# A change to a kernel

A Trainium2 kernel in Tile. Each change is traced through the code before it is run; then its result is given, and at the end why.

## The inputs

From the reference program:

~~~python
D_MODEL = 2048
BATCH = 1
SEQ = 512
DEPTH = 1
HEAD_DIM = 128
N_HEADS = D_MODEL // HEAD_DIM
N_FOX_HEADS = N_HEADS // 2
N_NSA_HEADS = N_HEADS - N_FOX_HEADS
NSA_GROUP = 4
NSA_KV_HEADS = N_NSA_HEADS // NSA_GROUP
D_MIX = (N_FOX_HEADS + N_NSA_HEADS) * HEAD_DIM
CMP_BLOCK = 32
CMP_STRIDE = 16
SLC_BLOCK = 64
SLC_TOPK = 16
WINDOW = 512
Q_BLOCK = 128
D_FF = -(-8 * D_MODEL // (3 * 256)) * 256
RMS_EPS = 1e-6
NEG_INF = -1e30
FORCE_SCORE = 1e9
FOX_W = N_FOX_HEADS * HEAD_DIM
NSA_W = N_NSA_HEADS * HEAD_DIM
KV_W = NSA_KV_HEADS * HEAD_DIM
IN_SPLITS = (FOX_W, FOX_W, FOX_W, N_FOX_HEADS, NSA_W, KV_W, KV_W, KV_W, KV_W, KV_W, KV_W, 3 * N_NSA_HEADS)
IN_WIDTH = sum(IN_SPLITS)
kernel_name = "hybrid_fox_nsa_parallel_heads"
_drawn_inputs = setup_inputs
def setup_inputs(seed: int = 0) -> dict:
    key = jax.random.key(seed)
    ks = jax.random.split(key, 20)
    f32 = jnp.float32
    nrm = lambda k, shape, s: jax.random.normal(k, shape, f32) * s
    gain = lambda k, shape: 1.0 + 0.02 * jax.random.normal(k, shape, f32)
    L = DEPTH
    return {
        "x": nrm(ks[0], (BATCH, SEQ, D_MODEL), 1.0),
        "attn_norm": gain(ks[1], (L, D_MODEL)),
        "w_in": nrm(ks[2], (L, D_MODEL, IN_WIDTH), D_MODEL ** -0.5),
        "fox_forget_bias": 3.0 + 0.5 * jax.random.normal(ks[3], (L, N_FOX_HEADS), f32),
        "fox_q_norm": gain(ks[4], (L, HEAD_DIM)),
        "fox_k_norm": gain(ks[5], (L, HEAD_DIM)),
        "nsa_q_norm": gain(ks[6], (L, HEAD_DIM)),
        "cmp_k_norm": gain(ks[7], (L, HEAD_DIM)),
        "slc_k_norm": gain(ks[8], (L, HEAD_DIM)),
        "win_k_norm": gain(ks[9], (L, HEAD_DIM)),
        "cmp_pos_k": nrm(ks[10], (L, CMP_BLOCK, HEAD_DIM), 0.02),
        "cmp_pos_v": nrm(ks[11], (L, CMP_BLOCK, HEAD_DIM), 0.02),
        "cmp_w_k": nrm(ks[12], (L, CMP_BLOCK, HEAD_DIM, HEAD_DIM), (CMP_BLOCK * HEAD_DIM) ** -0.5),
        "cmp_w_v": nrm(ks[13], (L, CMP_BLOCK, HEAD_DIM, HEAD_DIM), (CMP_BLOCK * HEAD_DIM) ** -0.5),
        "w_out": nrm(ks[14], (L, D_MIX, D_MODEL), D_MIX ** -0.5),
        "ffn_norm": gain(ks[15], (L, D_MODEL)),
        "w_gate": nrm(ks[16], (L, D_MODEL, D_FF), D_MODEL ** -0.5),
        "w_up": nrm(ks[17], (L, D_MODEL, D_FF), D_MODEL ** -0.5),
        "w_down": nrm(ks[18], (L, D_FF, D_MODEL), D_FF ** -0.5),
    }
def setup_inputs(seed=0):
    import zlib
    import numpy as np
    out = dict(_drawn_inputs(seed))
    spreads = {}
    factors = {'attn_norm': 4.775,
     'fox_q_norm': 8.0,
     'fox_k_norm': 8.0,
     'nsa_q_norm': 8.0,
     'cmp_k_norm': 8.0,
     'slc_k_norm': 8.0,
     'win_k_norm': 8.0,
     'cmp_pos_k': 31.684,
     'cmp_pos_v': 25.34,
     'ffn_norm': 3.953}
    for name, (base, spread) in spreads.items():
        noise = np.random.default_rng([zlib.crc32(name.encode()), seed]).standard_normal(out[name].shape)
        drawn = base * np.exp(spread * noise) if base else spread * noise
        out[name] = __import__('jax').numpy.asarray(drawn.astype(out[name].dtype))
    for name, factor in factors.items():
        out[name] = (out[name] * factor).astype(out[name].dtype)
    return out
~~~

## The kernel

This version passes the check below. Parts that the changes do not touch are left out, as marked.

~~~python
import itertools
from contextlib import ExitStack
import concourse.bass as bass
import concourse.tile as tile
from concourse import mybir
from concourse._compat import with_exitstack
from concourse.masks import make_identity
F32 = mybir.dt.float32
FR = mybir.dt.float32r
AF = mybir.ActivationFunctionType
OP = mybir.AluOpType
AX = mybir.AxisListType
PSUM = bass.MemoryType.PSUM
PACE = mybir.DependencyInfo(mybir.DependencyClass.Sync, mybir.DependencyReason.DATA)
P = 128
D = 2048
T = 512
NK = D // P
HD = 128
NH = 8
NB = T // P
DFF = 5632
NF = DFF // P
NJ = NF // 2
NG = 4
HALF = 8
SCALE = HD ** -0.5
EPS = 1e-6
BIG = 1e30
FAR = 1e33
V_FQ, V_FK, V_NQ, V_CK, V_SK, V_WK = range(6)
V_AN = 6
V_FN = V_AN + NK
V_PK = V_FN + NK
V_PV = V_PK + 32
V_N = V_PV + 32
POFF = (0, 128, 384, 768)
TOFF = (0, 512, 1024, 896)
PROD = ((1, 2, 0, 0), (6, 1, 1, 0), (0, 0, 2, 0), (5, 5, 0, 1), (3, 4, 1, 1), (4, 3, 2, 1), (2, 6, 3, 0))
FORM = 2 * 7 * 256
OFF_BIG = (0,) * 16
OFF_FORM = 48
LAG = 7
KV = 2 * 512 + 64
WARM = 9
SHIFT = 8
VOFF = 48
DOWN1 = ((2, 2, 0, 0), (0, 0, 0, 1), (1, 3, 1, 0), (3, 1, 1, 1))
DOWN2 = ((2, 2, 1, 0), (0, 1, 0, 0), (1, 0, 0, 1))
UNITS = 2 * NJ
SEVEN = range(2, 5)
SOME = ((1, 2, 0, 0), (0, 0, 2, 0), (2, 6, 3, 0))
OTHERS = ((4, 3, 2, 1), (5, 5, 0, 1), (6, 1, 1, 0), (3, 4, 1, 1))
@with_exitstack
def hybrid_layer(ctx: ExitStack, tc: tile.TileContext, xT, vec, ffb, wfg, wfirst, win, cmpw, wout, wos, wgu, wdn, out):
    nc = tc.nc
    pinned = [False]
    def pin(ins):
        return tc.keep_in_program_order(ins) if pinned[0] else ins
    def tt(*args, op):
        return pin(nc.vector.tensor_tensor(*args, op=op))
    def act(*args, **kw):
        return pin(nc.scalar.activation(*args, **kw))
    def load(dst, src):
        d = nc.sync.dma_start(dst, src)
        return tc.keep_in_program_order(d) if pinned[0] == "all" else d
    pers = ctx.enter_context(tc.tile_pool(name="pers", bufs=1))
    att = ctx.enter_context(ExitStack())
    ctx.enter_context(tc.tile_pool(name="pad", bufs=1, side="right")).tile([P, 112], F32, name="pad")
    wst_ = ctx.enter_context(ExitStack())
    wpl = wst_.enter_context(tc.tile_pool(name="wpl", bufs=1, side="right"))
    oxp = att.enter_context(tc.tile_pool(name="oxp", bufs=1))
    att2 = ctx.enter_context(ExitStack())
    ap_ = att2.enter_context(tc.tile_pool(name="att", bufs=1))
    ps = ctx.enter_context(tc.tile_pool(name="ps", bufs=1, space=PSUM))
    nc.scalar.preload_act_table_set("natural_log_exp_and_others")
    vt = pers.tile([P, V_N], F32, name="vt")
    bigm = pers.tile([P, 16 * 2 * T + 128], FR, name="bigm")
    def big(i):
        at = i * 2 * T + OFF_BIG[i]
        return bigm[:, at:at + 2 * T].rearrange("p (s t) -> p s t", s=2)
    dr = ctx.enter_context(tc.tile_pool(name="dr", bufs=1, space=bass.MemoryType.DRAM))
    wsum = [dr.tile([P, 2, T], F32, name=f"wsum{u}") for u in range(UNITS)]
    def weight_sums():
        for u0 in range(0, UNITS, 2):
            for u in (u0, u0 + 1):
                for i in range(2):
                    yield wsum[u][:, i], wdn[u, :, i * T:(i + 1) * T], {}
            for u in (u0, u0 + 1):
                for i in range(2):
                    yield wsum[u][:, i], wdn[u, :, 3 * T:], {"accum_op": OP.add}
    wsums = weight_sums()
    def sum_weights(after, steps=None):
        step = next(wsums if steps is None else steps, None)
        if step is not None:
            d = nc.gpsimd.dma_start(step[0], step[1], **step[2])
            tc.add_manual_dep(d.ins, after.ins.name, PACE)
    osum = [[dr.tile([P, 2, T], F32, name=f"osum{p}{t}") for t in range(4)] for p in range(len(SEVEN))]
    def out_weight_sums():
        for p, s in enumerate(osum):
            def raw(f, i):
                return wos[p, f, :, i * T:(i + 1) * T]
            for t, f in enumerate((0, 1, 1, 2)):
# ... lines 104 to 112 left out
    def ftile(name):
        return pers.tile([P, T], F32, tag="f", name=name, bufs=4)
    def split(dst, src, scale=None, neg=None):
        if scale is None:
            h = act(dst[:, 0], src, AF.Copy)
            tt(dst[:, 1], src, dst[:, 0].bitcast(F32), op=OP.subtract)
            return h
        else:
            nc.scalar.activation(dst[:, 0], src, AF.Copy, scale=scale)
            nc.vector.scalar_tensor_tensor(dst[:, 1], src, scale, dst[:, 0].bitcast(F32),
                                           op0=OP.mult, op1=OP.subtract)
    def cut(m, at, n):
        return m[:, at:at + n]
    def split2(dst, src, scale=None):
        if scale is None:
            h = act(dst[0], src, AF.Copy)
            tt(dst[1], src, dst[0].bitcast(F32), op=OP.subtract)
        else:
            h = act(dst[0], src, AF.Copy, scale=scale)
            nc.vector.scalar_tensor_tensor(dst[1], src, scale, dst[0].bitcast(F32), op0=OP.mult, op1=OP.subtract)
        return h
    def parts_tile(name):
        return wpl.tile([P, 2 * HALF * P + P], FR, tag="wp", name=name, bufs=2)
    def load_w(src, name, off=0):
        n = src.shape[-1]
        st = wpl.tile([P, HALF * P], F32, tag="ws", name=f"ws_{name}", bufs=3)
# ... lines 139 to 150 left out
    def mm3(o, lh, ll, rh, rl, start, stop):
        nc.tensor.matmul(o, lh, rh, start=start, stop=False)
        nc.tensor.matmul(o, lh, rl, start=False, stop=False)
        nc.tensor.matmul(o, ll, rh, start=False, stop=stop)
    POST = "post"
    late = [iter(())]
    def stagger(*gens):
        for g in gens:
            for i, mark in enumerate(g):
                if mark is POST:
                    run(late[0])
                    late[0] = g
                    break
                if i >= LAG and i % 2 == 0:
                    next(late[0], None)
                yield
    def run(steps):
        for _ in steps:
            pass
    def weave(main, side, n, m, d=0, r=0):
        done = 0
        for i, _ in enumerate(main):
            while done * (n - d) < (i + 1 - d) * (m - r) and next(side, side) is not side:
                done += 1
        run(side)
    def gemm_steps(o, srcs, mov, name):
        k = 0
        for j, src in enumerate(srcs):
            wp = load_w(src, f"{name}_{j}")
            for kk in range(src.shape[-1] // P):
                s = slice(kk * P, (kk + 1) * P)
                mm3(o, wp[0][:, s], wp[1][:, s], mov[k][:, 0, :], mov[k][:, 1, :],
                    k == 0, k == len(mov) - 1)
                k += 1
                yield
        assert k == len(mov)
    nc.scalar.dma_start(vt, vec)
    def v1(i):
        return vt[:, i:i + 1]
    ident = pers.tile([P, P], F32, name="ident")
# ... lines 191 to 193 left out
    ones = pers.tile([P, P], FR, name="ones")
    nc.vector.tensor_copy(ones, onesf)
    def rsqrt(dst, src, n, tmp, whole=True):
        nc.scalar.activation(dst, src, AF.Ln, scale=1.0 / n, bias=EPS)
        nc.scalar.activation(dst, dst, AF.Exp, scale=-0.5)
        nc.scalar.activation(tmp, dst, AF.Square)
        nc.vector.scalar_tensor_tensor(tmp, src, n * EPS, tmp, op0=OP.add, op1=OP.mult)
        if whole:
            nc.vector.tensor_scalar(tmp, tmp, -0.5 / n, 1.5, op0=OP.mult, op1=OP.add)
            nc.vector.tensor_tensor(dst, dst, tmp, op=OP.mult)
        else:
            nc.vector.scalar_tensor_tensor(dst, tmp, -3.0 * n, dst, op0=OP.add, op1=OP.mult)
    def colsum(o, src, fr):
        split2(fr, src)
        nc.tensor.matmul(o, ones, fr[0], start=True, stop=False)
        nc.tensor.matmul(o, ones, fr[1], start=False, stop=True)
    def loose(name, shape=(P, T)):
        return oxp.tile(list(shape), FR, tag="ox", name=name, bufs=16)
    xg = []
    acc = pers.tile([P, T], F32, name="acc")
    rstd = pers.tile([P, T], F32, name="rstd")
    def row_rstd(name):
        o = ps.tile([P, T], F32, tag="m", name=f"ps_{name}")
        colsum(o, acc, [loose(f"fr_{name}{p}") for p in range(2)])
        rsqrt(rstd, o, float(D), ftile(f"tmp_{name}"))
    E = ap_.tile([P, T], F32, tag="ck", name="E", bufs=2)
    nc.gpsimd.iota(E, pattern=[[-1, T]], base=384, channel_multiplier=1, allow_small_or_imprecise_dtypes=True)
    nc.gpsimd.affine_select(E, E, pattern=[[-1, T]], compare_op=OP.is_ge, fill=FAR, base=384, channel_multiplier=1)
    dc = ap_.tile([P, NB, 32], F32, name="dc")
    nc.gpsimd.iota(dc, pattern=[[P, NB], [-16, 32]], base=-31, channel_multiplier=1, allow_small_or_imprecise_dtypes=True)
    mc = ap_.tile([P, NB, 32], F32, name="mc")
    nc.vector.tensor_scalar(mc, dc, 0.0, None, op0=OP.is_ge)
    nc.gpsimd.affine_select(dc, dc, pattern=[[P, NB], [-16, 32]], compare_op=OP.is_ge, fill=FAR, base=-31, channel_multiplier=1)
    gains = ap_.tile([P, 6], F32, name="gains")
# ... lines 228 to 230 left out
    def gain(i):
        return gains[:, i:i + 1]
    rowsf = ftile("rowsf")[:, :64]
    nc.vector.tensor_tensor(rowsf, ident[:, :64], ident[:, 64:], op=OP.add)
    rows = ap_.tile([P, 64], FR, name="rows")
    nc.vector.tensor_tensor(rows, rowsf, rowsf[:, 31:32].to_broadcast([P, 64]), op=OP.add)
    rows3 = ap_.tile([P, 2, 3, 32], FR, name="rows3")
    for n in range(3):
        nc.vector.tensor_copy(rows3[:, :, n], rows.bitcast(F32).rearrange("p (g c) -> p g c", g=2))
    rcol = ap_.tile([P, NB], F32, name="rcol")
    tf = ap_.tile([P, NB, 32], F32, name="tf")
    nproj = [0]
    def scaled(z, name, early=False):
        t = oxp.tile([P, T], F32, tag="ox", name=f"t_{name}", bufs=16) if early else ftile(f"t_{name}")
        if early:
            b, c = [x.rearrange("p (n l) -> p n l", l=16) for x in (z, rstd)]
            nc.vector.tensor_tensor(t.rearrange("p (l n) -> p n l", l=16), b, c, op=OP.mult)
        else:
            nc.vector.tensor_tensor(t, z, rstd, op=OP.mult)
        return t
    def proj(name):
        z = ps.tile([P, T], F32, tag="g", name=f"ps_{name}", bufs=2)
        i = nproj[0]
        nproj[0] += 1
        yield from gemm_steps(z, [win[i, 0], win[i, 1]], xg, name)
        return scaled(z, name)
    live = {}
# ... lines 258 to 260 left out
    def normed(name, gain, tag, bufs=5):
# ... lines 262 to 265 left out
        sb = ap_.tile([P, T], F32, tag="sb", name=f"sb_{name}")
# ... lines 267 to 270 left out
        fr = ap_.tile([P, T], FR, tag="fr", name=f"fr_{name}")
        o = ps.tile([P, T], F32, tag="m", name=f"ss_{name}")
# ... lines 273 to 284 left out
        else:
            r = ap_.tile([P, KV], FR, tag=tag, name=name, bufs=bufs)
# ... lines 287 to 294 left out
        live[name] = r
    def values(pair, gcols=None):
        if gcols is None:
            z = [ps.tile([P, T], F32, tag="g", name=f"ps_{pair[0]}{b}", bufs=2) for b in range(2)]
            z = [z[t // 2][:, t % 2 * 2 * HD:(t % 2 + 1) * 2 * HD] for t in range(NB)]
        else:
            z = [ps.tile([P, T], F32, tag=tag, name=f"ps_{pair[0]}{t}", bufs=n)
# ... lines 302 to 304 left out
        for c in range(4):
# ... lines 306 to 311 left out
            else:
                st = wpl.tile([P, HALF * P], F32, tag="ws", name=f"ws_{name}", bufs=3)
# ... lines 314 to 327 left out
            for b in range(2):
# ... lines 329 to 337 left out
                if c == 3:
                    r = ap_.tile([P, KV], FR, tag="kv", name=f"{pair[0]}{b}", bufs=5)[:, :2 * T].rearrange("p (s t) -> p s t", s=2)
# ... lines 340 to 348 left out
        for n, name in enumerate(pair):
            def part(p, j, n=n, r=[live[pair[0], b] for b in range(2)]):
                return cut(r[j // 2][:, p], (2 * (j % 2) + n) * HD, HD)
            live[name] = part
    class Branch:
        def __init__(self, name, q, k, v, nbs, gcol, apart=False, first_keys=None):
            self.kc = None
            self.name, self.q, self.k, self.v, self.nbs, self.gcol, self.apart = name, q, k, v, nbs, gcol, apart
            self.first_keys = first_keys
        def scores(self):
            name, q, k = self.name, self.q, self.k
            self.p = p = ap_.tile([P, 1280], F32, tag="p", name=f"p_{name}", bufs=2)
            st = ap_.tile([P, 3, NB], F32, tag="st", name=f"st_{name}", bufs=4)
            for i in reversed(range(NB)):
                n = P * (i + 1)
                b = ps.tile([P, T], F32, tag="s", name=f"s_{name}{i}", bufs=2)
# ... lines 365 to 400 left out
        def transposes(self):
            name, p = self.name, self.p
            self.pt = {}
            if not self.apart:
                pt = ap_.tile([P, 2, 1280], FR, tag="pt", name=f"pt_{name}")
            for js in ((0,), (1, 3), (2,)):
                b = ps.tile([P, T], F32, tag="t", name=f"pT_{name}{js[0]}", bufs=2)
# ... lines 408 to 426 left out
        def pv(self, o, start, stop):
            v, pt = self.v, self.pt
            for n, j in enumerate((0, 1, 3, 2)):
                mm3(o[:, j * P:], v(0, j), v(1, j), *pt[j],
                    start and n == 0, stop and n == NB - 1)
                yield
    oT = {}
    def keep(h, o):
        oT[h] = oxp.tile([P, T], F32, tag="ox", name=f"o{h}", bufs=16)
        nc.scalar.activation(oT[h], o, AF.Copy)
    def windows(which, pos):
        for half in range(2):
            if half == 0:
                xb = qq.rearrange("p i s t -> p (i s t)")
            else:
                xb = ap_.tile([P, 2, 1280], FR, tag="pt", name=f"xb_{which}").rearrange("p s t -> p (s t)")
# ... lines 443 to 457 left out
    def compress(which):
        z = ps.tile([P, T], F32, tag="s", name=f"z_{which}", bufs=2)[:, :2 * P].rearrange("p (a c) -> p a c", a=2)
        wi = 0 if which == "kc" else 4
        for b in range(8):
            st = oxp.tile([P, T], F32, tag="ox", name=f"ws_{which}{b}", bufs=16)
            nc.sync.dma_start(st, cmpw[wi + b // 2, :, b % 2 * T:(b % 2 + 1) * T])
            wp = ap_.tile([P, KV], FR, tag="kv", name=f"wp_{which}{b}", bufs=5)[:, :2 * T].rearrange("p (s t) -> p s t", s=2)
# ... lines 465 to 472 left out
        zs = ap_.tile([P, 2, 2 * P], FR, tag="nb", name=f"zs_{which}", bufs=2)
# ... lines 474 to 476 left out
        r = ps.tile([P, T], F32, tag="t", name=f"zr_{which}", bufs=2)
        r, by = ([r[:64, :P]], [rows]) if which == "kc" else (
            [r[:96, g * P:(g + 1) * P] for g in range(2)], [rows3[:, g].rearrange("p n c -> p (n c)") for g in range(2)])
# ... lines 480 to 483 left out
        if which == "kc":
            zks = ftile("zks")[:64, :P]
            ss = ap_.tile([64, 4], F32, name="ss")
# ... lines 487 to 490 left out
            zkT = ps.tile([P, 64], F32, tag="t", name="zkT", bufs=2)
# ... lines 492 to 498 left out
    def compressed(h, pc, o):
# ... lines 500 to 502 left out
        t = ap_.tile([P, NB, 32], F32, tag="ct", name=f"ct{h}", bufs=1)
        st = ap_.tile([P, 3, NB], F32, tag="st", name=f"stc{h}", bufs=4)
# ... lines 505 to 517 left out
        b = ps.tile([P, T], F32, tag="t", name=f"pcT{h}", bufs=2)
# ... lines 519 to 526 left out
    qq = ap_.tile([P, 2, 2, T], FR, name="qq")
    gate = ap_.tile([P, NB, 24], F32, name="gate")
    cumd = dr.tile([NH, T], F32, name="cumd")
    ncq = ap_.tile([P, NB, NH], F32, name="ncq")
    Kc1 = ap_.tile([P, 64], FR, name="Kc1")
    Vc = [ap_.tile([96, P], FR, name=f"Vc{g}") for g in range(2)]
    tokens = {}
    def gates():
        bf = ap_.tile([P, NH], F32, name="bf")
# ... lines 536 to 539 left out
        lf = oxp.tile([P, T], F32, tag="ox", name="lf", bufs=16)[:, :3 * NB * NH].rearrange("p (n i h) -> p n i h", n=3, i=NB)
# ... lines 541 to 547 left out
        tri = ap_.tile([P, T], FR, tag="fr", name="tri")
# ... lines 549 to 554 left out
        cu = ps.tile([P, T], F32, tag="m", name="ps_cum")
# ... lines 556 to 564 left out
        tq = ps.tile([P, NB, NH], F32, tag="t", name="ps_cq", bufs=2)
# ... lines 566 to 568 left out
    def nsa(h):
        g = h // 4
        q = live.pop(f"qn{h}")
        nb = ap_.tile([P, T], F32, tag="nb", name=f"nb{h}", bufs=2)
        nc.gpsimd.tensor_scalar(nb, E, 2.0 ** -(h + 1), 0.0, op0=OP.mult, op1=OP.add)
        o = ps.tile([P, T], F32, tag="o", name=f"on{h}")
# ... lines 575 to 577 left out
        pc = ap_.tile([P, NB, 96], F32, name="pc")
# ... lines 579 to 588 left out
    def fox(h):
        q, k = [live.pop(f"{m}f{h}") for m in "qk"]
        ck = ap_.tile([P, T], F32, tag="ck", name=f"ckb{h}", bufs=2)
        nc.sync.dma_start(ck, cumd[h:h + 1].to_broadcast([P, T]))
        yield
        def nbs(i):
            n = P * (i + 1)
            nb = ap_.tile([P, T], F32, tag="nb", name=f"nbf{h}{i}", bufs=2)
            nc.gpsimd.tensor_scalar(nb[:, :n], ck[:, :n], ncq[:, i, h:h + 1], 1.0, op0=OP.add, op1=OP.mult)
            nc.gpsimd.affine_select(nb[:, n - P:n], nb[:, n - P:n], pattern=[[-1, P]], compare_op=OP.is_ge,
                                    fill=BIG, base=0, channel_multiplier=1)
            return nb[:, :n]
# ... lines 601 to 603 left out
        yield from f.transposes()
        f.v = live.pop(f"vf{h}")
        o = ps.tile([P, T], F32, tag="o", name=f"of{h}")
        yield from f.pv(o, True, True)
        keep(h, o)
    def chain(*gens):
        for g in gens:
            yield from g
    def nsa_q(h):
        return normed(f"qn{h}", gain(V_NQ), "q", 2)
    warm = ps.tile([P, T], F32, tag="g", name="ps_warm", bufs=2)
    for _ in range(WARM):
        nc.tensor.matmul(warm[:, :P], onesf, onesf, start=True, stop=True)
    first = [ps.tile([P, T], F32, tag=tag, name=f"ps_first{i}", bufs=n)
             for i, (tag, n) in enumerate((("s", 2), ("s", 2), ("t", 2), ("t", 2)))]
    for k in range(NK):
        xs = oxp.tile([P, T], F32, tag="ox", name=f"x_{k}", bufs=16)
        nc.sync.dma_start(xs, xT[k])
        ws = oxp.tile([P, T], F32, tag="ox", name=f"w0_{k}", bufs=16)
# ... lines 623 to 625 left out
        if k == 0:
            nc.vector.tensor_copy(wp[:, 0], ws)
            w_done = nc.scalar.activation(t[:, 0], xs, AF.Copy, scale=v1(V_AN))
            nc.vector.tensor_tensor(wp[:, 1], ws, wp[:, 0].bitcast(F32), op=OP.subtract)
            nc.vector.scalar_tensor_tensor(t[:, 1], xs, v1(V_AN), t[:, 0].bitcast(F32), op0=OP.mult, op1=OP.subtract)
# ... lines 631 to 641 left out
        if k == 0:
            tc.add_manual_dep(nc.scalar.activation(acc, xs, AF.Square).ins, w_done.ins.name, PACE)
        else:
            sq = ftile(f"sq{k}")
            nc.scalar.activation(sq, xs, AF.Square)
            nc.vector.tensor_tensor(acc, acc, sq, op=OP.add)
        xg.append(t)
    gcols = oxp.tile([P, T], F32, tag="ox", name="gcols", bufs=16).rearrange("p (k c) -> p k c", c=32)
    nc.sync.dma_start(gcols.rearrange("p k c -> p (k c)"), wfg)
# ... lines 651 to 653 left out
    def unload():
        for j, which in enumerate(("kc", "vc")):
            tokens[which] = []
            for g in range(2):
                tokens[which].append(scaled(first[2 * j + g], f"{which}{g}", True))
                yield
        tr = ps.tile([P, NB, NH], F32, tag="t", name="ps_rT", bufs=2)
        for i in range(NB):
            nc.tensor.transpose(tr[:, i, :], rstd[:NH, i * P:(i + 1) * P], ident[:NH, :NH])
        nc.vector.tensor_copy(rcol, tr[:, :, 0])
        yield
    N, NS, F, FS = 18, 25, 53, 13
# ... lines 666 to 669 left out
    def qf(h):
        return normed(f"qf{h}", gain(V_FQ), "q", 2)
    def kf(h):
        return normed(f"kf{h}", gain(V_FK), "kv", 5)
    def vf(h):
        return values((f"vf{h}", f"vf{h + 1}"))
# ... lines 676 to 689 left out
    last = fox(NH - 1)
    for i, _ in enumerate(stagger(vf(NH - 2))):
        if i in (0, 2, 4, 8, 10, 14):
            next(side)
            if i == 4:
                early = live["scaled"]
        if 18 <= i < 28 and i % 2 == 0:
            next(last)
    run(side)
# ... lines 699 to 702 left out
    for i, h in enumerate(order[:-1]):
        t = big(i)
        tc.add_manual_dep(split(t, oT[h]).ins, (early if i < 5 else scores_done).ins.name, PACE)
        om.append(t)
    run(last)
    t = big(NK - 1)
    split(t, oT[NH - 1])
    om.append(t)
    paced[0] = False
    att2.close()
    x1d = [dr.tile([P, T], F32, name=f"x1d{n}") for n in range(NK)]
    ad = [dr.tile([P, 7, 256], F32, name=f"ad{j}") for j in range(NJ)]
    fop = ctx.enter_context(ExitStack())
    fo = fop.enter_context(tc.tile_pool(name="fo", bufs=1))
    osums_a = fo.tile([P, HALF, 2, 4, 256], FR, name="osums_a")
    def activation_sums(u):
        a, b = [oT[n].rearrange("p (h t) -> p h t", h=2) for n in (NH + u, u)]
        if u % 2 == 0:
            f = fo.tile([P, 2 * T], F32, tag="ft", name=f"ft{u}").rearrange("p (f t) -> p f t", f=4)
            f = [f[:, 0:2], f[:, 2:4]]
        else:
            f = [oxp.tile([P, T], F32, tag="ox", name=f"ft{u}{i}", bufs=16).rearrange("p (f t) -> p f t", f=2) for i in range(2)]
        tt(f[0][:, 0], a[:, 1], a[:, 0], op=OP.subtract)
        tt(f[0][:, 1], a[:, 1], b[:, 1], op=OP.subtract)
        tt(f[1][:, 0], f[0][:, 1], a[:, 0], op=OP.subtract)
        split2([osums_a[:, u, p, 0:2] for p in range(2)], f[0])
        yield
        tt(f[1][:, 1], f[1][:, 0], b[:, 0], op=OP.add)
        split2([osums_a[:, u, p, 2:4] for p in range(2)], f[1])
        yield
    def form_sums(raw):
        tt(raw[:, 3:5], raw[:, 7:8].to_broadcast([P, 2, 256]), raw[:, 0:3:2], op=OP.subtract)
        tt(raw[:, 5], raw[:, 4], raw[:, 0], op=OP.subtract)
        tt(raw[:, 6], raw[:, 5], raw[:, 1], op=OP.add)
    def form_parts(pair, raw):
        split(forms[pair].rearrange("p s f t -> p s (f t)"), raw[:, 0:7].rearrange("p f t -> p (f t)"))
    def raw_forms(n, t):
        pair, second = n % HALF, n // HALF
        if not second:
            live["raw"] = ffp.tile([P, 8, 256], F32, tag="r", name=f"raw{pair}", bufs=2)
        raw = live["raw"]
        act(raw[:, 1:3] if second else raw[:, 0:8:7], t.rearrange("p (h t) -> p h t", h=2), AF.Copy, scale=v1(V_FN + n))
    def x1_steps(n, z, place=None, formed=False):
        xr = ftile(f"xr{n}") if place is None else oxp.tile([P, T], F32, tag="ox", name=f"xr{n}", bufs=16)
        load(xr, xT[n])
        t = ftile(f"x1_{n}") if place is None else place
        yield
        tt(t, z[0], xr, op=OP.add)
        pin(nc.scalar.dma_start(x1d[n], t)) if n == NK - 1 else nc.gpsimd.dma_start(x1d[n], t)
        yield
        if formed:
            raw_forms(n, t)
        sq = xr
        act(sq, t, AF.Square)
        if formed:
            yield
        if n == 0:
            pin(nc.vector.tensor_copy(acc, sq))
        else:
            tt(acc, acc, sq, op=OP.add)
        yield
    def form_again(pair):
        for n in (pair, pair + HALF):
            t = ftile(f"x1r_{n}")
            nc.gpsimd.dma_start(t, x1d[n])
            raw_forms(n, t)
        raw = live["raw"]
        form_sums(raw)
        yield raw
        form_parts(pair, raw)
        yield
    def halves(x):
        return x.rearrange("p (h t) -> p h t", h=2)
    def both(x):
        return x[:, None].to_broadcast([P, 2, 256])
    def put_together(q, c, e):
        s1, v = e[:, 0:256], e[:, 256:512]
        u = c[0][:, 256:512]
        act(s1, q[2][:, 0:256], AF.Copy)
        tt(halves(c[0]), halves(q[0]), both(s1), op=OP.add)
        tt(v, q[2][:, 256:512], u, op=OP.subtract)
        yield
        tt(halves(c[1]), halves(q[1]), both(v), op=OP.add)
        tt(u, u, q[1][:, 256:512], op=OP.subtract)
        yield
        tt(u, q[3][:, 0:256], u, op=OP.add)
    BUFS = {"s": 2, "t": 2, "g": 2, "o": 1, "m": 1}
    def bank(n, tag):
        return ps.tile([P, T], F32, tag=tag, name=f"po{n}", bufs=BUFS[tag])
    def two_tiles(z, j):
        st = wpl.tile([P, HALF * P], F32, tag="ws", name=f"ws_o0_{j}", bufs=3)
        for i in range(2):
            load(st[:, i * T:(i + 1) * T], wout[i * HALF, j // 2][:, j % 2 * T:(j % 2 + 1) * T])
        wp = parts_tile(f"wp_o0_{j}")
        wp = [cut(wp, at, HALF * P) for at in (0, HALF * P)]
        act(wp[0], st, AF.Copy)
        yield
        tt(wp[1], st, wp[0].bitcast(F32), op=OP.subtract)
        yield
        for kk in range(4):
            k = 4 * j + kk
            for i in range(2):
                c = slice(i * T + kk * P, i * T + (kk + 1) * P)
                mm3(z[i], wp[0][:, c], wp[1][:, c], om[k][:, 0, :], om[k][:, 1, :], k == 0, k == NK - 1)
    def parts_apart(src, name, off):
        st = wpl.tile([P, HALF * P], F32, tag="ws", name=f"ws_{name}", bufs=3)
        load(st, src)
        wp = parts_tile(f"wp_{name}")
        wp = [cut(wp, at + off, HALF * P) for at in (0, HALF * P)]
        act(wp[0], st, AF.Copy)
        yield
        tt(wp[1], st, wp[0].bitcast(F32), op=OP.subtract)
        yield
        return wp
    def one_tile(n, z, j):
        wp = yield from parts_apart(wout[n, j], f"o{n}_{j}", 0)
        if z[0] is None:
            z[0] = bank(n, z[1])
        for kk in range(HALF):
            k = HALF * j + kk
            c = slice(kk * P, (kk + 1) * P)
            mm3(z[0], wp[0][:, c], wp[1][:, c], om[k][:, 0, :], om[k][:, 1, :], k == 0, k == NK - 1)
    def one_of_seven(p, q, prod):
        fa, fb, b, h = prod
        src = wos[p, fb] if fb < 3 else osum[p][fb - 3].rearrange("p i c -> p (i c)")
        w = yield from parts_apart(src, f"o7_{p}_{fb}", VOFF - (SHIFT if fa == 1 else 0))
        if not q:
            q += [bank(f"{p}_{i}", tag) for i, tag in enumerate(("ttom", "ssgg")[p % 2])]
        for wp in range(2):
            for u in range(HALF):
                if fa < 3:
                    m, at = om[u + HALF * (fa > 0)], 256 * (fa == 2)
                    a = [m[:, xp, at:at + 256] for xp in range(2)]
                else:
                    a = [osums_a[:, u, xp, fa - 3] for xp in range(2)]
                for xp in range(2 - wp):
                    nc.tensor.matmul(q[b][:, h * 256:(h + 1) * 256], w[wp][:, u * P:(u + 1) * P], a[xp],
                                     start=(h == 0 and u == 0 and wp == 0 and xp == 0),
                                     stop=(u == HALF - 1 and wp == 1), skip_group_check=True)
    front, behind = {}, {}
    pieces = []
    def put(where, at, g):
        where.setdefault(at, []).append(g)
    both_z = [bank(n, "s") for n in (0, HALF)]
    pieces += [two_tiles(both_z, j) for j in range(4)]
    for i, n in enumerate((0, HALF)):
        g = x1_steps(n, both_z[i:])
        put(behind, 1, g)
        put(front, 3, g)
        put(behind, 3, g)
    for n, at in ((1, 4), (1 + HALF, 6)):
        z = [None, "g"]
        pieces += [one_tile(n, z, j) for j in range(2)]
        g = x1_steps(n, z)
        put(behind, at - 1, g)
        put(front, at + 1, g)
        put(behind, at + 1, g)
    sums_a = itertools.chain(*(activation_sums(u) for u in range(HALF)))
    for at, n in ((0, 2), (1, 2), (2, 2), (3, 1), (4, 2), (5, 2), (6, 2), (8, 1), (9, 1), (10, 1)):
        for _ in range(n):
            put(behind, at, sums_a)
    qs = [[] for _ in SEVEN]
    some = [[one_of_seven(p, q, prod) for prod in SOME] for p, q in enumerate(qs)]
    others = [[one_of_seven(p, q, prod) for prod in OTHERS] for p, q in enumerate(qs)]
    order7 = [some[0], some[1], others[0], others[1]]
    for p in range(2, len(SEVEN)):
        order7 += [some[p], others[p]]
    def seven_out(p):
        n = SEVEN[p]
        c = [oxp.tile([P, T], F32, tag="ox", name=f"c7_{n}{i}", bufs=16) for i in range(2)]
        xs = [x1_steps(n + HALF * i, c[i:], c[i]) for i in range(2)]
        for x in xs:
            next(x)
        yield
        steps = put_together(qs[p], c, ftile(f"e7_{n}"))
        next(steps)
        yield
        next(steps)
        yield
        run(steps)
        next(xs[0])
        yield
        next(xs[1])
        yield
        next(xs[0])
        yield
        next(xs[1])
        yield
    for g in order7:
        at = len(pieces)
        pieces += g
        if g in others:
            p = others.index(g)
            o = seven_out(p)
            put(behind, at - 2, o)
            put(behind, at + 1, o)
            put(front, at + 3, o)
            for d in (3, 4, 5, 6):
                put(behind, at + (d if p < len(SEVEN) - 1 else 3), o)
    n7 = len(pieces)
    again = [form_again(pair) for pair in range(HALF - 1)]
    for i, n in enumerate((5, 5 + HALF, 6, 6 + HALF, 7, 7 + HALF)):
        z = [None, "s" if i < 2 else "g"]
        pieces += [one_tile(n, z, j) for j in range(2)]
        def tail(n=n, z=z):
            x = x1_steps(n, z, formed=(n % HALF == 7))
            if n == 7 + HALF:
                live["x1s"] = x
            next(x)
            yield
            next(x)
            yield
            if n == 7:
                next(x)
                live["raw7"] = live["raw"]
            next(x)
            yield
        g = tail()
        at = n7 + 2 * i
        put(behind, at, g)
        if n != 7 + HALF:
            put(front, at + 1, g)
            put(behind, at + 1, g)
    for i, g in enumerate(again):
        put(behind, n7 + i + (1 if i < 6 else 2), g)
        if i < 6:
            put(behind, n7 + i + 2, g)
    for piece in pieces[:2]:
        for _ in range(2):
            next(piece)
    pinned[0] = "compute"
    for c, piece in enumerate(pieces):
        run(piece)
        work = behind.pop(c, [])
        if c in front:
            for g in front.pop(c):
                next(g, None)
            n = 0
# ... lines 941 to 948 left out
            next(piece)
        for g in work[n:]:
            next(g, None)
        if c == n7 - 1:
            fop.close()
            att.close()
            ffp = ctx.enter_context(tc.tile_pool(name="ffp", bufs=1, reuse_waits="tile"))
            forma = ffp.tile([P, 2 * FORM + OFF_FORM], FR, tag="fa", name="forma", bufs=1)
            formx = ffp.tile([P, 2 * FORM], FR, name="formx")
            formy = [ffp.tile([P, FORM], FR, tag=f"fy{i}", name=f"formy{i}", bufs=1) for i in range(2)]
            where = [(forma, OFF_FORM), (forma, FORM + OFF_FORM)]
            where += [(formx, i * FORM) for i in range(2)] + [(m, 0) for m in formy]
            where += [(bigm, OFF_FORM), (bigm, 3 * FORM + 128 + OFF_FORM)]
            forms = [cut(m, at, FORM).rearrange("p (s f t) -> p s f t", s=2, f=7) for m, at in where]
    assert not front and not behind
    pinned[0] = "all"
    live["raw"], x1s = live["raw7"], live["x1s"]
    wst_.close()
    fpl = ctx.enter_context(tc.tile_pool(name="fpl", bufs=1, side="right", reuse_waits="tile"))
    cb = fpl.tile([P, 4, T], F32, name="cb")
    ca = fpl.tile([P, 4, T], F32, name="ca")
    fpl.tile([P, 256], F32, name="gap")
    cc = fpl.tile([P, 2, T], F32, name="cc")
    cslots = [ca[:, 0:2], ca[:, 2:4], cc]
    asum = cb.rearrange("p a t -> p (a t)").rearrange("p (f t) -> p f t", f=8)
    def ctile():
        cslots.append(cslots.pop(0))
        return cslots[-1]
    raws = {}
    ORDER = list(range(2 * NJ * NG))
    ORDER[-2:] = ORDER[:-3:-1]
    def fetch(i):
        if i >= 2 * NJ * NG:
            return
        if i in (1, 4):
            r = (asum if i == 1 else ca.rearrange("p a t -> p (a t)").rearrange("p (f t) -> p f t", f=8))
        else:
            pool, tag, bufs = (fpl, "r0", 1) if i == 0 or i % 3 == 2 else (ffp, "r", 2)
            r = pool.tile([P, 8, 256], F32, tag=tag, name=f"r{i}", bufs=bufs)
        raws[i] = r
        load(r[:, 0:4].rearrange("p f c -> p (f c)"), wgu[i // NG % 2, i // NG // 2, ORDER[i] % NG])
    def sums(i):
        r = raws[i]
        tt(r[:, 4:6], r[:, 1:3], r[:, 0:1].to_broadcast([P, 2, 256]), op=OP.add)
        tt(r[:, 6], r[:, 4], r[:, 2], op=OP.add)
        tt(r[:, 7], r[:, 6], r[:, 3], op=OP.add)
    def part_steps(i):
        r = raws.pop(i)
        n = FORM // 2
        dst = [cut(bigm, FORM * (1 + i % 2) + 128 + at, n) for at in (0, n + (SHIFT if i == 1 or i % 48 == 7 else 0))]
        src = r[:, 1:8].rearrange("p f c -> p (f c)")
        split_w[i] = [x.rearrange("p (f c) -> p f c", f=7) for x in dst]
        h = act(dst[0], src, AF.Copy)
        for _ in range(2 if i % 40 == 20 else 1):
            sum_weights(h)
        yield
        tt(dst[1], src, dst[0].bitcast(F32), op=OP.subtract)
    def parts(i):
        run(part_steps(i))
    def evict(q, name):
        c = ctile()
        live[name] = c
        yield from put_together(q, [c[:, 0], c[:, 1]], ftile(f"e_{name}"))
    fr2 = big(15)
    def row_rstd2(os):
        tmp = ftile("tmp_r2")
        for h, o in enumerate(os):
            c = slice(h * 256, (h + 1) * 256)
            for hl in range(2):
                nc.tensor.matmul(o, ones, fr2[:, hl, c], start=False, stop=(hl == 1), skip_group_check=True)
            rsqrt(rstd[:, c], o, float(D), tmp[:, c])
    def gate_out(j, q):
        yield from evict(q, f"g{j}")
        g = live[f"g{j}"]
        tt(g, g, rstd[:, None, :].to_broadcast([P, 2, T]), op=OP.mult)
        yield
        act(g, g, AF.Silu)
        yield
    def up_out(j, q):
        yield from evict(q, f"u{j}")
        g, u = live.pop(f"g{j}"), live.pop(f"u{j}")
        tt(asum[:, 0:6:5], u[:, :, 0:256], g[:, :, 0:256], op=OP.mult)
        yield
        tt(asum[:, 1:7:5], u[:, :, 256:512], g[:, :, 256:512], op=OP.mult)
        tt(asum[:, 2:4], asum[:, 0:1].to_broadcast([P, 2, 256]), asum[:, 1:6:4], op=OP.subtract)
        tt(asum[:, 7], asum[:, 3], asum[:, 1], op=OP.subtract)
        tt(asum[:, 4], asum[:, 7], asum[:, 6], op=OP.add)
        yield
        pin(nc.scalar.dma_start(ad[j], asum[:, 1:8]))
    WAT = [(formx, 80)] + [(bigm, i * 32 * P) for i in range(3)]
    AAT = [(formx, 33 * P), (bigm, 96 * P + OFF_FORM), (bigm, 112 * P + OFF_FORM)]
    FREE = 13
    RING = [(fpl, "r0", 1), (ffp, "r", 2), (ffp, "r", 2)]
    raww, rawa, ahead = {}, {}, {}
    turn = [0, 0]
    def fetch2(dst, src):
        d = nc.sync.dma_start(dst, src)
        tc.keep_in_program_order(d)
        return d
    def t2(j):
        m, at = (live["fa"], j - 8) if 8 <= j < 16 else (live["fy"][j > 6], j if j < 7 else max(0, j - 15))
        return cut(m, at * T, T)
    def pass_of(i):
        return i // (2 * NJ), i // NJ % 2, i % NJ
    def load_w(i):
        p, second, j = pass_of(i)
        u = p * NJ + j
        if not second and j < 2:
            r = cut(live["fa"], 4 * j * T, 4 * T)
        else:
            pool, tag, bufs = RING[turn[0] % 3]
            turn[0] += 1
            r = pool.tile([P, 4 * T], F32, tag=tag, name=f"wd{i}", bufs=bufs)
# ... lines 1062 to 1069 left out
    def load_a(i):
        second, j = pass_of(i)[1:]
        at = (8 + 2 * (turn[1] % 3)) * T
        turn[1] += 1
        rawa[i] = cut(live["fa"], at, (3 if second else 4) * 256)
        d = fetch2(rawa[i], ad[j][:, 4:7] if second else ad[j][:, 0:4])
        if i == 2:
            tc.add_manual_dep(d.ins, live["w0"].ins.name, PACE)
    def keep_t2(i):
        r = raww.pop(i)
        tt(t2(i % NJ), r[:, T:2 * T], r[:, 2 * T:3 * T], op=OP.add)
    def splits(i):
# ... lines 1082 to 1085 left out
        if n_late >= 0:
            if n_late == 0:
                live["late"] = ffp.tile([P, FORM], FR, tag="fy0", name="wlate", bufs=1)
            w_at = [(live["late"], 80), *(WAT[(3 * NJ + FREE + n) % 4] for n in range(4))][n_late % 5]
            a_at = [(bigm, 3 * 2 * T + OFF_FORM), *(AAT[(3 * NJ + FREE + n) % 3] for n in range(3))][n_late % 4]
        m, at = w_at
        w = [cut(m, at + h * (n * T + (SHIFT if i % 24 == 0 else 0)), n * T) for h in range(2)]
        m, at = a_at
        step = 8 * T if n_late >= 0 and n_late % 4 == 0 else n * 256
        a = [cut(m, at + h * step, n * 256) for h in range(2)]
        if second:
            r, t = raww.pop(i), t2(j)
            tt(r[:, T:2 * T], r[:, :T], t, op=OP.add)
        if i < 4 * NJ - 1:
            split2(a, rawa.pop(i))
        if second:
            split2([x[:, 2 * T:] for x in w], t)
            split2([x[:, :2 * T] for x in w], r[:, :2 * T])
        else:
            live.setdefault("w0", split2(w, raww[i]))
        if i == 4 * NJ - 1:
            split2(a, rawa.pop(i))
        return [[x.rearrange("p (f c) -> p f c", f=n) for x in y] for y in (w, a)]
    SETS = (("s", "s", "t", "o"), ("g", "g", "m", "t"))
    LAST = 2 * NJ * NG - 1
# ... lines 1111 to 1114 left out
    sums(0)
    next(again[6])
    parts(0)
    sums(1)
# ... lines 1119 to 1125 left out
    for j in range(NJ):
        for which in range(2):
            q = [ps.tile([P, T], F32, tag=tag, name=f"q{which}{j}_{i}", bufs=BUFS[tag])
                 for i, tag in enumerate(SETS[which])]
            for g in range(NG):
                i = (2 * j + which) * NG + g
# ... lines 1132 to 1138 left out
                if i == LAST - 2:
                    live["fa"] = ffp.tile([P, 2 * FORM + OFF_FORM], F32, tag="fa", name="rawm", bufs=1)
                    for n in range(2):
                        load_a(n)
                        run(load_w(n))
                w = split_w.pop(i)
                for wp in range(2):
                    for kk in range(2):
                        k = 2 * (ORDER[i] % NG) + kk
                        a = forms[k]
                        cs = slice(kk * P, (kk + 1) * P)
                        for fa, fb, b, h in PROD:
                            o = q[b][:, h * 256:(h + 1) * 256]
                            for xp in range(2 - wp):
                                nc.tensor.matmul(o, w[wp][:, fb, cs], a[:, xp, fa],
                                                 start=(k == 0 and h == 0 and wp == 0 and xp == 0),
                                                 stop=(g == NG - 1 and kk == 1 and wp == 1), skip_group_check=True)
                if i == 0:
# ... lines 1157 to 1175 left out
    live["fy"] = [ffp.tile([P, FORM], F32, tag=f"fy{i}", name=f"t2m{i}", bufs=1) for i in range(2)]
    def banks(name, tags):
        return [ps.tile([P, T], F32, tag=tag, name=f"{name}_{i}", bufs=BUFS[tag]) for i, tag in enumerate(tags)]
    kept = [cb, ca]
    def keep1(q, b):
        act(kept[0][:, q], b[0], AF.Copy)
        tt(halves(kept[1][:, q]), halves(b[1]), both(kept[0][:, q, :256]), op=OP.add)
    def fold_early(q):
        y = [k[:, q] for k in kept]
        tt(halves(y[1]), halves(y[1]), both(y[0][:, 256:]), op=OP.subtract)
        yield
        tt(y[0][:, :256], y[0][:, :256], y[1][:, :256], op=OP.subtract)
        yield
        for i in range(2):
            tt(y[i], y[i], rstd, op=OP.mult)
            pin(nc.gpsimd.dma_start(y[i], x1d[8 + 2 * q + i], accum_op=OP.add))
            yield
    def finish_late(q, b):
# ... lines 1194 to 1198 left out
        def residual(i):
            pin(nc.gpsimd.dma_start(acc, x1d[2 * q + i]))
        def put(i):
            tt(y[i], y[i], acc, op=OP.add)
            pin(nc.gpsimd.dma_start(out[2 * q + i], y[i]))
        residual(1)
        tt(s4, s4, y[0][:, 256:], op=OP.add)
        tt(halves(y[1]), halves(y[1]), both(s4), op=OP.subtract)
        yield
        tt(y[0][:, :256], y[0][:, :256], y[1][:, :256], op=OP.subtract)
        tt(y[0], y[0], s62, op=OP.add)
        yield
        tt(y[1], y[1], rstd, op=OP.mult)
# ... lines 1212 to 1214 left out
        tt(y[0], y[0], rstd, op=OP.mult)
# ... lines 1216 to 1223 left out
        tt(y[1], y[1], t4, op=OP.subtract)
# ... lines 1225 to 1227 left out
        tt(t62, b[0], rstd, op=OP.mult)
        tt(y[0], y[0], t62, op=OP.add)
        fetch2(out[n], y[0])
        yield
    TAGS = ("ss", "to", "gg", "mt")
# ... lines 1233 to 1238 left out
        def got(j):
            i = ps_ * NJ + j
            if i not in ahead:
                load_a(i)
                run(load_w(i))
                ahead[i] = splits(i)
                if not second:
                    keep_t2(i)
            return j, *ahead.pop(i)
# ... lines 1248 to 1280 left out
        def last(q):
            if not second:
                keep1(q, b[q])
                if p:
                    ends.append(fold_early(q))
            elif p:
                next(live.setdefault(f"end{q}", finish(q, b[q])))
            else:
                ends.append(finish_late(q, b[q]))
                next(ends[-1])
# ... lines 1291 to 1300 left out
def _tiles(w, np):
    k, n = w.shape
    w = w.reshape(2, k // (2 * P), P, n // P, P)
    return np.ascontiguousarray(w.transpose(3, 0, 2, 1, 4)).reshape(n // P, 2, P, -1)
def _blocks(w, np):
    w = w.reshape(2, NG, 2, P, -1, 2, P)
    w = np.stack([w[0, ..., 1, :], w[0, ..., 0, :], w[1, ..., 1, :], w[1, ..., 0, :]])
    return np.ascontiguousarray(w.transpose(4, 1, 3, 0, 2, 5)).reshape(-1, NG, P, 4 * 2 * P)
def kernel(x, attn_norm, w_in, fox_forget_bias, fox_q_norm, fox_k_norm, nsa_q_norm, cmp_k_norm, slc_k_norm,
# ... lines 1310 to 1313 left out
    def f(a):
        return np.asarray(a)[0]
    wi = f(w_in)
    cut = {}
    at = 0
# ... lines 1319 to 1362 left out
    args = [nc.dram_tensor(n, a.shape, mybir.dt.from_np(a.dtype), kind="ExternalInput").ap()
            for n, a in arrays.items()]
    args.append(nc.dram_tensor("out", (NK, P, T), F32, kind="ExternalOutput").ap())
# ... lines 1366 to 1371 left out
~~~

## The check

Each version is built for the chip and then run in the instruction-level simulator with its race detector on. The run must end, and the outputs must be finite and agree with the reference within bounds. A version can fail by a data race, a semaphore race, a deadlock, NaN or inf, wrong values, a read of memory that it has not written, or a refusal by the build. The simulator fills memory that was never written with NaN and refuses most reads of bytes that still belong to an earlier tile. Tile gives a tile its slot at its first write; tiles of one tag take their slots in the order in which the code first writes them, while other ready work may be reordered; a deadlock over slots is found when the kernel is built. The race detector takes semaphore waits and drains, with what follows from them, as order. Queue order serves between TensorE's matmuls and transposes, except in the row-tile case below; on another engine it does not order a compute instruction's write after an earlier compute instruction's read, whatever the distance. It also counts as data races, when nothing orders them, two engines on one PSUM bank and 32-partition quadrant, reads included; two matmuls from different row tiles of one tiling mode into one bank and quadrant; and two Pool instructions in which different Q7 cores both read or both write the same 16 partitions, the cores being counted from each operand's start partition. A wait on an engine's compute instruction covers its earlier compute instructions. Most reads of SBUF or PSUM bytes last written under another tensor's name are refused, padding included.

## Change 1, to the kernel above

~~~diff
--- before.py
+++ after.py
@@ -762,14 +762,22 @@
             tt(acc, acc, sq, op=OP.add)
         yield
     def form_again(pair):
-        for n in (pair, pair + HALF):
-            t = ftile(f"x1r_{n}")
-            nc.gpsimd.dma_start(t, x1d[n])
-            raw_forms(n, t)
+        ts = [ftile(f"x1r_{n}") for n in (pair, pair + HALF)]
+        for i, t in enumerate(ts):
+            nc.gpsimd.dma_start(t, x1d[pair + HALF * i])
+        yield
+        for i, t in enumerate(ts):
+            raw_forms(pair + HALF * i, t)
         raw = live["raw"]
         form_sums(raw)
-        yield raw
-        form_parts(pair, raw)
+        dst = forms[pair].rearrange("p s f t -> p s (f t)")
+        src = raw[:, 0:7].rearrange("p f t -> p (f t)")
+        if pair < 6:
+            act(dst[:, 0], src, AF.Copy)
+        yield
+        if pair == 6:
+            act(dst[:, 0], src, AF.Copy)
+        tt(dst[:, 1], src, dst[:, 0].bitcast(F32), op=OP.subtract)
         yield
     def halves(x):
         return x.rearrange("p (h t) -> p h t", h=2)
@@ -839,7 +847,7 @@
                     nc.tensor.matmul(q[b][:, h * 256:(h + 1) * 256], w[wp][:, u * P:(u + 1) * P], a[xp],
                                      start=(h == 0 and u == 0 and wp == 0 and xp == 0),
                                      stop=(u == HALF - 1 and wp == 1), skip_group_check=True)
-    front, behind = {}, {}
+    loads, front, behind = {}, {}, {}
     pieces = []
     def put(where, at, g):
         where.setdefault(at, []).append(g)
@@ -847,14 +855,14 @@
     pieces += [two_tiles(both_z, j) for j in range(4)]
     for i, n in enumerate((0, HALF)):
         g = x1_steps(n, both_z[i:])
-        put(behind, 1, g)
+        put(loads, 1, g)
         put(front, 3, g)
         put(behind, 3, g)
     for n, at in ((1, 4), (1 + HALF, 6)):
         z = [None, "g"]
         pieces += [one_tile(n, z, j) for j in range(2)]
         g = x1_steps(n, z)
-        put(behind, at - 1, g)
+        put(loads, at - 1, g)
         put(front, at + 1, g)
         put(behind, at + 1, g)
     sums_a = itertools.chain(*(activation_sums(u) for u in range(HALF)))
@@ -894,7 +902,7 @@
         if g in others:
             p = others.index(g)
             o = seven_out(p)
-            put(behind, at - 2, o)
+            put(loads, at - 2, o)
             put(behind, at + 1, o)
             put(front, at + 3, o)
             for d in (3, 4, 5, 6):
@@ -919,14 +927,15 @@
             yield
         g = tail()
         at = n7 + 2 * i
-        put(behind, at, g)
+        put(loads, at, g)
         if n != 7 + HALF:
             put(front, at + 1, g)
             put(behind, at + 1, g)
-    for i, g in enumerate(again):
-        put(behind, n7 + i + (1 if i < 6 else 2), g)
-        if i < 6:
-            put(behind, n7 + i + 2, g)
+    for g, at in zip(again, (0, 1, 3, 4, 6, 7, 9)):
+        put(loads, n7 + at - 1, g)
+        behind.setdefault(n7 + at, []).append(g)
+        if at < 9:
+            behind.setdefault(n7 + at + 1, []).insert(0, g)
     for piece in pieces[:2]:
         for _ in range(2):
             next(piece)
@@ -949,6 +958,8 @@
             next(piece)
         for g in work[n:]:
             next(g, None)
+        for g in loads.pop(c, ()):
+            next(g)
         if c == n7 - 1:
             fop.close()
             att.close()
@@ -960,7 +971,7 @@
             where += [(formx, i * FORM) for i in range(2)] + [(m, 0) for m in formy]
             where += [(bigm, OFF_FORM), (bigm, 3 * FORM + 128 + OFF_FORM)]
             forms = [cut(m, at, FORM).rearrange("p (s f t) -> p s f t", s=2, f=7) for m, at in where]
-    assert not front and not behind
+    assert not loads and not front and not behind
     pinned[0] = "all"
     live["raw"], x1s = live["raw7"], live["x1s"]
     wst_.close()
~~~

### Trace

**Step 1, the diff.**
- `form_again`: both `ftile`s (tag "f", 4 slots) and their DMAs from `x1d` form a first step. `raw_forms`, `form_sums` and, for `pair < 6`, the ScalarE copy into `dst[:, 0]` form a second. The subtract into `dst[:, 1]` is a third, with the copy in front of it for pair 6.
- `loads`: a third schedule dictionary.
- The first steps of the `x1_steps` generators, `seven_out` and `tail` move from `behind` to `loads`.
- `again`: load at n7+at-1, second step at n7+at, and, if at < 9, third step at n7+at+1 in front of the list, with at = 0, 1, 3, 4, 6, 7, 9.
- Main loop: `loads` is served after `work` and before the `c == n7 - 1` block. The assert names it too.

**Step 2, piece numbers.** There are 4 + 4 = 8 pieces, then some0 8, some1 11, others0 14, others1 18, some2 22, others2 25, so n7 = 29. Twelve pieces follow, 29 to 40. The load keys are 1, 3, 5, then 12, 16, 23, then tails 29, 31, 33, 35, 37, 39, and again 28, 29, 31, 32, 34, 35, 37. All are at most 40, so the assert holds. Each generator is fresh at its load, so a bare `next(g)` cannot raise StopIteration.

**Step 3, early moves.** At c = 1 the loads of xr0 and xr8 now follow `sums_a`. Those sums take "ft" and "ox" tiles, while xr0 and xr8 take "f", so no tag order changes. At c = 3, `behind` first finishes x1_0 and x1_8, then xr1 is loaded; c = 5 is alike. For `seven_out(2)`, `behind[23]` holds the sixth advance of `seven_out(1)`, and the new load follows it as before. Its seven advances are load 23, behind 26, front 28 and four at behind 28, which matches its seven yields.

**Step 4, do the f slots suffice?** Walked in code order:
- c = 28: e7_4 had its last use at `seven_out`'s third step, in front. The loads take x1r_0 and x1r_8: 2 live.
- c = 29: again0's second step reads both by `raw_forms`. The loads then take xr5, x1r_1, x1r_9: 3 live.
- c = 30: front writes x1_5: 4 live. Behind is [again0 third, tail5, again1 second]; afterwards none is live.
- c = 31: xr13, x1r_2, x1r_10: 3. At c = 32 x1_13 makes 4; tail13 and again2 free all, then x1r_3 and x1r_11 are loaded.
- c = 33: again3 frees its two, xr6 is loaded. At c = 34 x1_6 makes 2, tail6 frees both, x1r_4 and x1r_12 are loaded.
- c = 35: again4 frees them; xr14, x1r_5, x1r_13: 3. At c = 36 x1_14 makes 4, all freed.
- c = 37: xr7, x1r_6, x1r_14: 3. At c = 38 x1_7 makes 4, all freed. At c = 39, xr15: 1.

The count never passes 4. Each tile's first write follows, in code order, the last access of the one it replaces, so pinned VectorE and ScalarE work cannot close a cycle.

**Step 5, does every `x1d` read follow its write?** Pairs 0 to 3 were written before c = 28. `x1d[4]` and `x1d[12]` are written in behind 28 and read by the load at 34. `x1d[5]` is written in front 30 and `x1d[13]` in front 32, both read at 35. `x1d[6]` is written in front 34 and `x1d[14]` in front 36, read at 37. The Trainium skill's DMA page says one queue does not order a dependent DMA, and asks for a completion wait. Here both ends are Tile-tracked accesses of one `dr` tile, written first in the code, so the tracker supplies that wait.

**Step 6, is `ffp` or `forms` used before it exists?** again0's step at c = 28 precedes `ffp = ctx.enter_context(...)`, but it touches only "f" in `pers` and `x1d`. Its second step, the first to need `ffp`, comes at 29. The pool and `forms` are made at the end of 28.

**Step 7, earlier writes over freed memory.** raw0 and `forma` are now written at 29. The area held `osums_a` and "ox" tiles. Their last readers are the matmuls of piece 28 and the x1 steps ended by behind 28, all earlier in the code, so the release waits point backwards. The first steps of piece 29 may be issued inside the left-out part of the loop; they use `wpl`, which stays open. Pairs 2 to 5 land in `formx` and `formy`, also inside `ffp`.

**Step 8, pair 6 and `bigm`.** `forms[6]` is columns 48 to 3632 of `bigm`, the bytes of `om[0]` to `om[3]`. Pieces 38 to 40 still read those. The condition `if pair < 6` keeps the copy out of the second step, and both writes occur in `next(again[6])`, after the loop and after `sums(0)`, the old place. This closes what would have been corruption.

**Step 9, which raw is which?** `behind[38]` is [tail7, again6], since the tails were put first. tail7's third step allocates raw7 and stores `live["raw7"] = live["raw"]` at once. again6 then sets `live["raw"]` to raw6 and keeps it locally. After the loop `live["raw"]` becomes raw7 again for n = 15, so columns 1 and 2 of raw7 receive x1 of 15 as intended.

**Step 10, r slots.** raw0 lives 29 to 30 and is released by the inserted third step before raw1 is written. Could the swapped order stall `fetch(3)`, the first later user of "r" in `ffp`? r3 takes the slot of whichever of raw6 and raw7 is released first. Loads are pinned there, but xr15 and r0 to r2 come before r3 in fetch order, and finishing raw6 is not seen to need a load behind r3. The lines placing that fetch and `form_parts(7)` are left out, so a small doubt stays.

**Step 11, arithmetic and operands.** `dst` and `src` are the views `form_parts` used, with ScalarE Copy and VectorE subtract on SBUF as in `split`. Columns 0 and 7 come from the first `raw_forms`, 1 and 2 from the second, 3 to 6 from `form_sums`, so all seven read columns are written. Nothing rewrites `raw` between the copy and the subtract. For pairs 0 to 5 the third step runs in the loop, so both parts exist before the gate matmuls; pair 6 gets its third step by the printed `next(again[6])`. Its dropped yield value is unused there.

**Step 12, forecast.** No fault is found. The riskiest new accesses are the four simultaneous "f" tiles at 30, 32, 36 and 38, closed by `work` running before `loads`, and pair 6's copy into `bigm`, closed by `if pair == 6` after the yield. The remaining doubt is the swapped raw order against left-out lines. A pass is expected.

Verdict before the run: it passes the check (chance of passing: 86 in 100).

### Result

The version passed the check. It also gave the right result on a Trainium2 chip.

## Why change 1 passed

A near version deadlocked:

~~~text
DeadlockException: Deadlock detected!
Tile x1r_11_7885 (needed by I-7887, InstDMACopy from kernel.py::767) is waiting for a slot of tag 'f' of pool 'pers' (bufs=4); all of that tag's slots are held by x1r_10_7851, x1r_2_7850, x1r_3_7884, xr13_7847.
Tile ws_o7_0_8015 (needed by I-8016, InstDMACopy from kernel.py::65) is waiting for a slot of tag 'ws' of pool 'wpl' (bufs=3); all of that tag's slots are held by ws_o14_0_7932, ws_o14_1_7975, ws_o6_1_7890.
If the tiles on a line above must be live at the same time, raise bufs= for their tag or give some of them another tag.
  line 1377, in kernel: with tile.TileContext(nc) as tc:
~~~

From that version to this one:

~~~diff
--- before.py
+++ after.py
@@ -943,6 +943,4 @@
     for c, piece in enumerate(pieces):
         run(piece)
-        for g in loads.pop(c, ()):
-            next(g)
         work = behind.pop(c, [])
         if c in front:
@@ -961,4 +959,6 @@
         for g in work[n:]:
             next(g, None)
+        for g in loads.pop(c, ()):
+            next(g)
         if c == n7 - 1:
             fop.close()
~~~

The tightest place is tag "f", `bufs=4`, around pieces 31 and 32. `loads` is served after `for g in work[n:]`. At c = 31 that leaves xr13, x1r_2 and x1r_10. At c = 32 x1_13 takes the fourth slot, then `tail` and again2's `raw_forms` finish. Only after that are x1r_3 and x1r_11 loaded.

The near version served `loads` straight after `run(piece)`. x1r_3 then took the fourth slot and x1r_11 became a fifth, which is the message's list: x1r_10, x1r_2, x1r_3 and xr13 held. A fifth tile alone need not be fatal: at c = 29 x1r_9 would wait only for again0's `raw_forms`, first in `behind[29]`. At c = 32 the wait closes a likely cycle. x1_13's first write must follow x1r_11's in the tag. `behind[32]` holds tail13 before again2, and both are pinned on ScalarE, so x1_13's `act(sq, t, AF.Square)` stands in front of the `raw_forms` that would free x1r_2 and x1r_10. The "ws" line for ws_o7_0 is likely the stalled pieces behind it.

The rule comes from the check's statement on first writes within a tag, with `keep_in_program_order` in the code.

The trace in hindsight. The forecast was right, and step 4 decided it: its slot walk gives at most 4 live "f" tiles and recounts correctly at 30, 32, 36 and 38.

Step 8 is false in "Pieces 38 to 40 still read those". `one_tile` with j = 0 reads om[0] to om[7] and with j = 1 reads om[8] to om[15]. Pieces 38 and 40 have j = 1, so after again6's second step only piece 39 reads om[0] to om[3]. The reason for `if pair < 6` stands.

Step 10 left the swapped raw6 and raw7 order open on left-out fetch lines; the passing build settles that it does not deadlock.

To carry over. When loads are issued ahead in a software pipeline, count the live tiles of their tag at the exact point in the step where the loads stand, and check whether the reader that frees a slot is pinned behind work whose own tile of that tag comes later.
